# A change to a kernel

A Trainium2 kernel in raw Bass. Each change is traced through the code before it is run; then its result is given, and at the end why.

## The inputs

From the reference program:

~~~python
D_MODEL = 1024
BATCH = 1
SEQ = 128
DEPTH = 1
DEC_BATCH = 1
DEC_SEQ = 512
PAST_LEN = 256
GRID_W = 64
CONV_WIDTH = 512
CONV_K = 3
NA_HEADS = 8
NA_HEAD_DIM = 64
NA_WIDTH = NA_HEADS * NA_HEAD_DIM
WIN_H = 8
WIN_W = 16
COL_BLOCK = 16
COL_BAND = 32
PEER_HEADS = 8
PEER_KEY_DIM = 256
N_KEYS = 128
N_EXPERTS = N_KEYS * N_KEYS
PEER_TOPK = 16
PEER_BLOCK = 128
LN_EPS = 1e-5
NEG_INF = -1e30
ALPHA = (2 * DEPTH) ** 0.25
BETA = (8 * DEPTH) ** -0.25
IN_COLS = 3 * CONV_WIDTH + 3 * NA_WIDTH + 2 * D_MODEL
IN_SPLITS = (CONV_WIDTH, 2 * CONV_WIDTH, 3 * CONV_WIDTH,
             3 * CONV_WIDTH + NA_WIDTH, 3 * CONV_WIDTH + 2 * NA_WIDTH,
             3 * CONV_WIDTH + 3 * NA_WIDTH, 3 * CONV_WIDTH + 3 * NA_WIDTH + D_MODEL)
kernel_name = "hybrid_flow_shortconv_natten_peer_step"
_drawn_inputs = setup_inputs
def setup_inputs(seed: int = 0) -> dict:
    key = jax.random.key(seed)
    ks = jax.random.split(key, 24)
    def nrm(k, shape, s):
        return jax.random.normal(k, shape, jnp.float32) * s
    cache_shape = (DEC_BATCH, DEPTH, PAST_LEN, NA_HEADS, NA_HEAD_DIM)
    return {
        'x_prompt': nrm(ks[0], (BATCH, SEQ, D_MODEL), 1.0),
        'x_sample': nrm(ks[1], (DEC_BATCH, DEC_SEQ, D_MODEL), 1.0),
        'cache_k': nrm(ks[2], cache_shape, 1.0),
        'cache_v': nrm(ks[3], cache_shape, 1.0),
        'c': nrm(ks[4], (DEC_BATCH, D_MODEL), 1.0),
        'c_ctx': nrm(ks[5], (D_MODEL,), 1.0),
        'w_ada': nrm(ks[6], (DEPTH, D_MODEL, 6 * D_MODEL), 0.5 * D_MODEL ** -0.5),
        'b_ada': nrm(ks[7], (DEPTH, 6 * D_MODEL), 0.02),
        'w_in': nrm(ks[8], (DEPTH, D_MODEL, IN_COLS), D_MODEL ** -0.5),
        'conv_w': nrm(ks[9], (DEPTH, CONV_K, CONV_WIDTH), CONV_K ** -0.5),
        'w_conv_out': nrm(ks[10], (DEPTH, CONV_WIDTH, D_MODEL), CONV_WIDTH ** -0.5),
        'w_na_out': nrm(ks[11], (DEPTH, NA_WIDTH, D_MODEL), NA_WIDTH ** -0.5),
        'rpb': nrm(ks[12], (DEPTH, NA_HEADS, 2 * WIN_H - 1, 2 * WIN_W - 1), 0.1),
        'w_o': nrm(ks[13], (DEPTH, D_MODEL, D_MODEL), BETA * D_MODEL ** -0.5),
        'ln1_g': 1.0 + nrm(ks[14], (DEPTH, D_MODEL), 0.02),
        'ln1_b': nrm(ks[15], (DEPTH, D_MODEL), 0.02),
        'w_query': nrm(ks[16], (DEPTH, D_MODEL, PEER_HEADS * PEER_KEY_DIM), D_MODEL ** -0.5),
        'sub_keys': nrm(ks[17], (DEPTH, PEER_HEADS, 2, N_KEYS, PEER_KEY_DIM // 2), (PEER_KEY_DIM // 2) ** -0.5),
        'expert_u': nrm(ks[18], (DEPTH, N_EXPERTS, D_MODEL), D_MODEL ** -0.5),
        'expert_v': nrm(ks[19], (DEPTH, N_EXPERTS, D_MODEL), BETA),
        'ln2_g': 1.0 + nrm(ks[20], (DEPTH, D_MODEL), 0.02),
        'ln2_b': nrm(ks[21], (DEPTH, D_MODEL), 0.02),
    }
def setup_inputs(seed=0):
    import zlib
    import numpy as np
    out = dict(_drawn_inputs(seed))
    spreads = {}
    factors = {'cache_k': 7.762, 'cache_v': 6.773, 'rpb': 64.0, 'ln2_g': 8.702, 'ln2_b': 8.108}
    for name, (base, spread) in spreads.items():
        noise = np.random.default_rng([zlib.crc32(name.encode()), seed]).standard_normal(out[name].shape)
        drawn = base * np.exp(spread * noise) if base else spread * noise
        out[name] = __import__('jax').numpy.asarray(drawn.astype(out[name].dtype))
    for name, factor in factors.items():
        out[name] = (out[name] * factor).astype(out[name].dtype)
    return out
~~~

## The kernel

This version passes the check below. Parts that the changes do not touch are left out, as marked.

~~~python
from contextlib import ExitStack
import numpy as np
import concourse.bass as bass
from concourse import mybir
ALU = mybir.AluOpType
ACT = mybir.ActivationFunctionType
AX = mybir.AxisListType.X
F32 = mybir.dt.float32
U32 = mybir.dt.uint32
P = 128
D = 1024
KD = D // P
CTX, LAT = 128, 512
NT = CTX + LAT
TILES = NT // P
SECTIONS = ((0, CTX), (CTX, LAT))
GRID_W, ROWS = 64, 8
PAST = 256
HEADS, HD = 8, 64
WIN_W, COL_BLOCK, COL_BAND = 16, 16, 32
WIDE = COL_BLOCK + COL_BAND
BLOCKS = GRID_W // COL_BLOCK
RPB_H, RPB_W = 15, 31
PEER_HEADS, TOPK, NKEYS = 8, 16, 128
HK = PEER_HEADS * TOPK
CAND = TOPK * TOPK
KEPT = CAND // 2
GROUP = 8
GROUPS = HK // GROUP
# ... lines 30 to 34 left out
HALF = 512
MERGE = ("gconv", "gna", "branch")
# ... lines 37 to 42 stand in the diff
GATHERED = 3
DTOK = len(DENSE) * P
KEYHALF = NKEYS // 2
STREAM = 2 * NKEYS
RING = 4
BATCH = 8
BY_SCALE = 5
BATCHES = DTOK // BATCH
BAND_START = [min(max(j * COL_BLOCK - WIN_W // 2, 0), GRID_W - COL_BAND) for j in range(BLOCKS)]
MASK_OF = [0, 1, 1, 2]
def window_mask():
    m = np.zeros((P, 3, COL_BAND), np.float32)
    for j in (0, 1, 3):
        for p in range(P):
            q = j * COL_BLOCK + p % COL_BLOCK
            start = min(max(q - WIN_W // 2, 0), GRID_W - WIN_W)
            cols = BAND_START[j] + np.arange(COL_BAND)
# ... lines 60 to 70 left out
        for hf in range(2):
# ... lines 72 to 75 left out
PROJ = (0, 2, 1, 5, 3, 4)
# ... lines 77 to 92 left out
def backbone(nc, x_prompt, x_sample, xT, ck_T, cache_v, c_T, w_ada, b_ada, w_in, convw_T, w_branch,
# ... lines 94 to 96 left out
    mods_d = nc.dram_tensor("mods_d", (2, 6 * D), F32, kind="Internal").ap()
# ... lines 98 to 101 left out
    with ExitStack() as ctx:
        def sem(name):
            return ctx.enter_context(nc.semaphore(name))
        arena = ctx.enter_context(nc.sbuf_tensor("arena", [P, 53184], F32))
        psum = ctx.enter_context(nc.psum_tensor("psum", [P, 8 * HALF], F32))
        def bank(b, n=1):
            return psum[:, b * HALF:(b + n) * HALF]
        YS = bank(6, 2)
        def at(off, *shape):
            n = int(np.prod(shape))
            v = arena[:, off:off + n]
            if len(shape) == 2:
                v = v.rearrange("p (a b) -> p a b", b=shape[1])
            if len(shape) == 3:
                v = v.rearrange("p (a b c) -> p a b c", b=shape[1], c=shape[2])
            return v
        W_AT = [4096 * i for i in range(WSLOTS)] + [31744]
        W, W_FLAT, W_PARTS = [[at(o, *shape) for o in W_AT] for shape in ((KD, HALF), (KD * HALF,), (4, KD * P))]
        UR = [at(12288 + 1024 * i, D) for i in range(GROUP)]
        UT = at(20480, KD, NT)
        Aq, Bk, Cy = at(25600, 4, NT), at(28160, 4, NT), at(30720, 4, NT)
        YNA = [at(33280, 4, CTX), at(33792, 4, LAT)]
# ... lines 124 to 133 left out
        V = [at(17408, 1, HALF), at(33792, TILES - 1, HALF)]
        KTOK = at(17920, HALF)
        S = [[at(12288 + HALF * i, HALF) for i in range(2)], [at(8192 + HALF * i, HALF) for i in range(3)]]
# ... lines 137 to 143 left out
        H = at(25600, KEYHALF, DTOK)
        RINGS = [at(8192 + 1024 * i, D) for i in range(RING)]
        XR = [at(18432, D)] + [at(40960 + 1024 * (e % 2), D) for e in range(1, TILES)]
        U2 = [at(19456, D)] + [at(29696 + 1024 * (e % 2), D) for e in range(1, TILES)]
# ... lines 148 to 157 stand in the diff
        small = [47104]
        def keep(*shape):
# ... lines 160 to 164 left out
        SW = keep(4, NKEYS)
        IDN = keep(P)
        IDXF = keep(2 * PEER_HEADS * TOPK)
        EID, GATE, DOTS = [keep(HK).bitcast(U32)], [keep(HK)], [keep(HK)]
        RIGHT_LOW = at(small[0], HEADS // 2, ROWS, COL_BAND)
        SPREAD = {e: keep(3, P) for e in DENSE}
        EID, GATE, DOTS = EID + [keep(HK).bitcast(U32)], GATE + [keep(HK)], DOTS + [keep(HK)]
        DGATE = {e: at(4 * P + P * d, HK) for d, e in enumerate(DENSE)}
        DOT, NUM = keep(GROUP), [keep(GROUP).bitcast(U32) for _ in range(2)]
# ... lines 174 to 177 left out
        SMAX, TOPS, GSUM = keep(HK), keep(PEER_HEADS, TOPK), keep(PEER_HEADS)
        POS, PA, AF, BF = SW[:, 0, :].bitcast(U32), SW[:, 1, :].bitcast(U32), SW[:, 2, :], SW[:, 3, :]
        SPARE = small[0]
# ... lines 181 to 186 stand in the diff
            if i >= UPPER_UT:
                c, q = divmod(i - UPPER_UT, 4)
                return UT[:, 2 * q:2 * (q + n), c * P:(c + 1) * P]
            off, first, _ = [r for r in UPPER if r[1] <= i][-1]
# ... lines 191 to 225 left out
        q_done, q_out, ss_done, ss_out, topk_step, pick_step, gexp_done = (
            sem("q_done"), sem("q_out"), sem("ss_done"), sem("ss_out"), sem("topk_step"), sem("pick_step"), sem("gexp_done"))
        x1_in, u2_in = [sem(f"x1_in{e}") for e in range(TILES)], sem("u2_in")
        prm2_in, u_land, v_land = sem("prm2_in"), [sem(f"u_land{i}") for i in range(GROUP)], [
            sem(f"v_land{i}") for i in range(GROUP)]
        num_ready, u_free, v_free, dots_out = sem("num_ready"), sem("u_free"), sem("v_free"), sem("dots_out")
        gelu_done, weighed = sem("gelu_done"), sem("weighed")
        fin_step, fsqrt_done = sem("fin_step"), sem("fsqrt_done")
        y_out = sem("y_out")
        ctx_u2_in, late_u2_in = sem("ctx_u2_in"), sem("late_u2_in")
        ring_in, ring_out = [sem(f"ring_in{i}") for i in range(RING)], sem("ring_out")
        dgelu_out, spread_done, spread_out = sem("dgelu_out"), sem("spread_done"), sem("spread_out")
# ... lines 238 to 243 stand in the diff
            slot = n % WSLOTS
# ... lines 245 to 262 left out
        def weights(pe, key):
            pe.wait_ge(w_land[slot_of[key]], landed[key])
            return W[slot_of[key]]
        def merge_weights(pe, kind, s, hf, c):
            if hf == 0:
                weights(pe, (kind, s, 0))
            else:
                pe.wait_ge(part_land[MERGE.index(kind)][c], 16 * (s + 1))
# ... lines 271 to 274 left out
            return PT[0][n] if n < 2 else PT[1][n % 2]
# ... lines 276 to 281 stand in the diff
            return score_load(n) + KEYHALF
        def score_bank(m):
            return bank(m % 4 if m < KEYHALF // 2 else m % 2)
        block = ctx.enter_context(nc.Block())
        @block.sync
        def _(sp):
            sp.wait_ge(cond_in, 48)
            for key in loads:
# ... lines 290 to 321 left out
                elif kind == "gna":
                    sp.dma_start(dst, w_in[8 + key[2]]).then_inc(done, 16)
                elif kind == "branch":
                    sp.dma_start(dst, w_branch[key[2]]).then_inc(done, 16)
                elif kind == "out":
                    sp.dma_start(dst, w_o[key[2]]).then_inc(done, 16)
                else:
                    sp.dma_start(dst, w_query[key[2]]).then_inc(done, 16)
# ... lines 330 to 336 stand in the diff
                sp.dma_start(rows(y_prompt, y_sample, e), X1B[e]).then_inc(y_out, 16)
            sp.wait_ge(store_out[1], 32)
            sp.wait_ge(merge_step, 32)
            sp.dma_start(U2B[1], u2_d[P:2 * P, :]).then_inc(u2_in, 16)
            sp.wait_ge(q_done, 4 * TILES - 3)
            for n in range(STREAM):
# ... lines 343 to 358 stand in the diff
                i += KEYHALF * half
                if n % (STREAM // 2) < KEYHALF:
                    src = expert_uT[i]
                else:
                    src = expert_v[0, (i - KEYHALF) * NKEYS:(i - KEYHALF + 1) * NKEYS, :]
                sp.dma_start(RINGS[n % RING], src).then_inc(ring_in[n % RING], 16)
# ... lines 365 to 369 left out
        def _(pool):
# ... lines 371 to 392 left out
            pool.wait_ge(proj_out, 4)
# ... lines 394 to 427 stand in the diff
            pool.wait_ge(consts_in, 48)
# ... lines 429 to 434 left out
            for i, half in enumerate(RIGHT_HIGH):
                h0 = HEADS // 2 + 2 * i
                for h in (h0, h0 + 1):
                    raw = WB[:, h, :, 0:COL_BAND].rearrange("p (a r) c -> p a r c", a=2)
                    mask = MASK[:, 2:3, :].unsqueeze(1).to_broadcast([P, 2, ROWS // 2, COL_BAND])
                    pool.tensor_tensor(bias_of(h, BLOCKS - 1), raw, mask, ALU.add).then_inc(bias_masked, 1)
            pool.wait_ge(bias_masked, 6)
# ... lines 442 to 459 stand in the diff
                w = weights(pe, ("ada", g))
# ... lines 461 to 472 left out
            def project(s, n):
                w = weights(pe, ("in", s, PROJ[n]))
                values = PROJ[n] == 5
# ... lines 476 to 588 left out
            def attention(lo, hi):
# ... lines 590 to 596 left out
                pe.wait_ge(po_out, outputs_upto(hi - 1))
            def expert_scores(m):
                b = score_bank(m)
                if m >= KEYHALF // 2 + 2:
# ... lines 601 to 606 stand in the diff
                    pe.wait_ge(q_out, 4 * TILES)
# ... lines 608 to 635 left out
            def expert_values(n):
# ... lines 637 to 640 left out
                if n >= KEYHALF and n % 2 == 0:
                    pe.wait_ge(product, BATCHES + (n - KEYHALF) // 2 + 1)
                pe.wait_ge(ring_in[load % RING], 16 * (load // RING + 1))
                for d in range(len(DENSE)):
                    own = H[:, n, d * P:(d + 1) * P] if n < KEYHALF else upper(n - KEYHALF, 1)[:, d, :]
                    for hf in range(2):
# ... lines 647 to 652 stand in the diff
                for hf in range(2):
                    for c in range(4):
                        d = 8 * s + 4 * hf + c
# ... lines 656 to 676 left out
                def turn_u2(e):
# ... lines 678 to 680 left out
                    for k in range(KD):
# ... lines 682 to 687 stand in the diff
                        pe.wait_ge(ln_step, LNS * (e - 2) + 1)
                    for hf in range(2):
                        w = weights(pe, ("out", s, hf))
                        for k in range(KD):
                            mm = pe.matmul(bank(2 * (e % 2) + hf), MT[s][:, k, loc], w[:, k, :], start=k == 0,
# ... lines 693 to 698 stand in the diff
                else:
# ... lines 700 to 712 left out
                for i in range(4 * tiles[0], 4 * tiles[-1] + 4):
                    e, qg = ORDER[i // 4], i % 4
# ... lines 715 to 718 left out
                    for c in range(4):
                        for k in range(KD):
                            mm = pe.matmul(bank(i % 2)[:, c * P:(c + 1) * P], w[:, k, c * P:(c + 1) * P],
                                           UT[:, k, e * P:(e + 1) * P], start=k == 0, stop=k == KD - 1)
                    mm.then_inc(q_done, 1)
                    if i == 4:
# ... lines 725 to 730 stand in the diff
            for n in range(6):
# ... lines 732 to 734 left out
            for m in range(KEYHALF // 2):
                if m in SPREAD_AT:
                    spread(SPREAD_AT[m])
# ... lines 738 to 749 stand in the diff
                act.dma_start(dst, src).then_inc(cond_in, 16)
# ... lines 751 to 841 left out
            def diagonal(n):
# ... lines 843 to 845 left out
                act.activation(DIAG[n % 3], IDN, ACT.Copy, scale=RINV[:, n % 3, 0:1]).then_inc(diag_done, 1)
# ... lines 847 to 852 stand in the diff
                t0, n_tok = SECTIONS[s]
# ... lines 854 to 861 left out
                for i in range(8):
# ... lines 863 to 866 left out
                    src = bank(0, 2).rearrange("p (a b) -> p a b", a=2)[:, :, 0:n_tok]
                    act.activation(SG[s], src, ACT.Sigmoid).then_inc(sig_out, 1)
# ... lines 869 to 874 stand in the diff
                    act.activation(RSTD[:, 0:1], MV[:, 1:2], ACT.Sqrt).then_inc(sqrt_done, 1)
# ... lines 876 to 878 left out
                    act.activation(UT[:, :, e * P:(e + 1) * P], bank(4, 2).rearrange("p (k t) -> p k t", t=P),
                                   ACT.Copy).then_inc(ut_out, 1)
# ... lines 881 to 901 left out
            def deviation(e):
                act.wait_ge(fin_step, FIN * TURN[e] + 6)
                act.activation(RSTD[:, 0:1], MV[:, 1:2], ACT.Sqrt).then_inc(fsqrt_done, 1)
# ... lines 905 to 926 left out
            def lift(i):
# ... lines 928 to 933 left out
                for c in range(2):
                    first = KEYHALF + UPPER_UT + 4 * c
                    dst = UT[:, d:KD:2, c * P + t0:c * P + t0 + BATCH]
# ... lines 937 to 949 left out
            for m in range(KEYHALF // 2):
                if m in SPREAD_AT:
# ... lines 952 to 973 stand in the diff
        def _(dve):
            def statistics(step, base, out):
                for hf in range(2):
                    dve.bn_stats(STAT[:, 6 * hf:6 * hf + 6], out[:, hf * HALF:(hf + 1) * HALF]).then_inc(step, 1)
# ... lines 978 to 1058 left out
            def normalise(n):
# ... lines 1060 to 1065 left out
                for i in range(parts):
                    v = s_buf(n)[:, i * (HALF // parts):(i + 1) * (HALF // parts)]
# ... lines 1068 to 1074 stand in the diff
                dve.wait_ge(u_free, GROUP * g + (HK * e + 2 * GROUP))
                dve.tensor_copy(DOTS[e % 2][:, bass.ds(GROUP * g, GROUP)], DOT).then_inc(dots_out, 1)
                dve.wait_ge(dots_out, GROUPS * e + g + 1)
# ... lines 1078 to 1088 left out
            def route(e, part):
# ... lines 1090 to 1109 left out
                def done(ins):
                    step[0] += 1
                    ins.then_inc(pick_step, 1)
                def settle():
                    dve.wait_ge(pick_step, step[0])
                cands = CANDS[e][:, :, 0:KEPT].rearrange("p h (a b) -> p h a b", b=TOPK)
                eq = EQ[e].rearrange("p h (a b) -> p h a b", b=TOPK)
                pos = POS.rearrange("p (h k) -> p h k", k=TOPK)
# ... lines 1118 to 1124 stand in the diff
                def places(lo):
                    for h in range(PEER_HEADS):
                        done(dve.max_index(pos[:, h, lo:lo + 8], TOPS[:, h, lo:lo + 8], CANDS[e][:, h, 0:KEPT]))
# ... lines 1128 to 1154 left out
                elif part == 3:
# ... lines 1156 to 1165 left out
                    settle()
                    key_numbers(0)
# ... lines 1168 to 1175 stand in the diff
                    done(dve.reciprocal(GSUM, GSUM))
                    settle()
# ... lines 1178 to 1180 left out
            def section(s):
                n_tok = SECTIONS[s][1]
                tiles = (0,) if s == 0 else (1, 2, 3, 4)
                for i in range(8):
# ... lines 1185 to 1187 left out
                    dve.wait_ge(merge_done, d + 1)
                    dve.tensor_tensor(sg, sg, bank(2, 2).rearrange("p (a b) -> p a b", a=2)[:, :, 0:n_tok],
# ... lines 1190 to 1197 stand in the diff
                    dve.wait_ge(wo_done, e + 1)
                    dve.wait_ge(prm_in[s], 80)
# ... lines 1200 to 1202 left out
                    dve.tensor_tensor(xr, bank(2 * (e % 2), 2), PRM[s][0], ALU.mult).then_inc(ln_step, 1)
                    dve.wait_ge(ln_step, base + 1)
                    dve.scalar_tensor_tensor(xr, xb, ALPHA, xr, ALU.mult, ALU.add).then_inc(ln_step, 1)
                    dve.wait_ge(ln_step, base + 2)
                    statistics(ln_step, base + 2, xr)
                    normed(ln_step, base + 2, xr, PRM[s][1], PRM[s][2], sqrt_done, e + 1)
                    dve.wait_ge(ln_step, base + 10)
# ... lines 1210 to 1217 stand in the diff
                if e == 0:
                    dve.wait_ge(ss_done, si + 1)
# ... lines 1220 to 1227 left out
                for lo in (0, 8):
                    for c in range(4):
                        src = sc[:, c * P:(c + 1) * P] if lo == 0 else SW[:, c, :]
                        dve.max(VAL[:, best(c, lo)], src).then_inc(topk_step, 1)
                    dve.wait_ge(topk_step, 20 * si + 4 + 12 * (lo // 8))
                    for c in range(4):
                        src = sc[:, c * P:(c + 1) * P] if lo == 0 else SW[:, c, :]
                        dve.max_index(idx[:, best(c, lo)], VAL[:, best(c, lo)], src).then_inc(topk_step, 1)
                    if lo == 0:
                        for c in range(4):
                            dve.match_replace(SW[:, c, :], VAL[:, best(c, 0)], sc[:, c * P:(c + 1) * P], LOWEST
# ... lines 1239 to 1251 stand in the diff
                dve.wait_ge(fin_step, base + 1)
                dve.scalar_tensor_tensor(x1, x1, ALPHA, y, ALU.mult, ALU.add).then_inc(fin_step, 1)
# ... lines 1254 to 1260 stand in the diff
                end_finish(e)
            def groups(e, lo, hi):
                if lo == hi:
                    return
                with dve.Fori(lo, hi) as g:
                    dot_products(e, g, 0, GROUP)
# ... lines 1267 to 1300 stand in the diff
                d, t0 = divmod(i * BATCH, P)
                keys_i, keys_j = [SPREAD[DENSE[d]][:, n, t0:t0 + BATCH].unsqueeze(2) for n in range(2)]
                full = [P, BATCH, NKEYS]
                dve.wait_ge(ring_out, KEYHALF)
# ... lines 1305 to 1311 left out
                gate = SPREAD[DENSE[d]][:, 2, t0 + BY_SCALE:t0 + BATCH].unsqueeze(2)
# ... lines 1313 to 1315 left out
            def gate_products(i):
                own = H[:, :, i * BATCH:(i + 1) * BATCH]
                src = bank(2 * (i % 2), 2).rearrange("p (t i) -> p i t", i=NKEYS)
                dve.wait_ge(placed, i + 1)
                dve.tensor_tensor(own, src[:, 0:KEYHALF, :], own, ALU.mult).then_inc(product, 1)
            def upper_product(n):
                m = KEYHALF // 2 + n
                own = upper(2 * n, 2)
                dve.wait_ge(dgelu_out, m + 1)
                if n == 0:
                    dve.wait_ge(lifted, BATCHES)
# ... lines 1327 to 1333 stand in the diff
            def gates():
                for i in range(BATCHES):
# ... lines 1336 to 1342 left out
            dve.memset(DOT, 0.0).then_inc(u_free, GROUP)
            dve.wait_ge(u_free, GROUP)
# ... lines 1345 to 1347 left out
            groups(0, *CTX_GROUPS)
# ... lines 1349 to 1354 stand in the diff
            g = 0
            for n, (do, e, part) in enumerate(
                    [(rank_keys, 3, qg) for qg in range(4)] + [(route, 3, part) for part in range(PARTS)]
# ... lines 1358 to 1371 stand in the diff
            dve.wait_ge(late_u2_in, 16)
            groups(2, 0, LAG)
            m = 0
            for n in range(GROUP * (GROUPS - LAG)):
                row_pair(n)
# ... lines 1377 to 1407 stand in the diff
def bias_at():
# ... lines 1409 to 1451 left out
~~~

## The check

Each version is built for the chip and then run in the instruction-level simulator with its race detector on. The run must end, and the outputs must be finite and agree with the reference within bounds. A version can fail by a data race, a semaphore race, a deadlock, NaN or inf, wrong values, a read of memory that it has not written, or a refusal by the build. The simulator fills memory that was never written with NaN and refuses most reads of bytes that still belong to an earlier tile.

## Change 1, to the kernel above

~~~diff
--- before.py
+++ after.py
@@ -37,6 +37,8 @@
 WSLOTS = 3
 QUAD = P // 4
 LAG = 2
+ROUND = 4
+ROUNDS = P // ROUND
 ORDER = (0, 1, 3, 4, 2)
 TURN = {e: n for n, e in enumerate(ORDER)}
 DENSE = (3, 4)
@@ -148,10 +150,10 @@
         CANDS = [at({0: 12288, 2: 25600}.get(e, 41984), PEER_HEADS, CAND) for e in range(TILES)]
         EQ = [at({0: 14336, 1: 28672, 2: 27648}.get(e, 45056), PEER_HEADS, CAND) for e in range(TILES)]
         LATE = {e: at(o, 4, HALF) for e, o in ((1, 26624), (3, 35840), (4, 37888), (2, 39936))}
-        VR = [UR] + [[at(26624 + 1024 * i, D) for i in range(GROUP)]] * (TILES - 1)
+        VR = [at(26624 + 1024 * i, D) for i in range(GROUP)]
         U2B = [at(47104, D), at(44032, D), at(25600, D)]
-        X1B = [at(1024, D)] + [at(37888 + 1024 * (e - 1), D) for e in range(1, TILES)]
-        PRM2 = [[at(2048 + 1024 * i, D) for i in range(3)], [at(34816 + 1024 * i, D) for i in range(3)]]
+        X1B = [at(37888, D)] + [at(37888 + 1024 * (e - 1), D) for e in range(1, TILES)]
+        PRM2 = [at(34816 + 1024 * i, D) for i in range(3)]
         HOT_J, HOT_I = [[at(8192 + 1024 * (i + n), BATCH, NKEYS) for i in (0, 2)] for n in (0, 1)]
         SCORED = [UT[:, 4 * i:4 * i + 4, 2 * P:3 * P] for i in range(2)]
         DIGITS = {e: [at(2 * P * d, HK), at(2 * P * d + P, HK)] for d, e in enumerate(DENSE)}
@@ -181,6 +183,12 @@
         LEFT = keep(HEADS, ROWS, COL_BAND)
         assert small[0] <= 53184, small[0]
         RIGHT_HIGH = [buf[:, :, 0:CTX] for buf in (Aq, Bk)]
+        NUMBERS = [EID[0], EID[1], SPREAD[DENSE[0]][:, 0, :].bitcast(U32)]
+        GATES = [GATE[0], GATE[1], SPREAD[DENSE[0]][:, 1, :]]
+        PICKS = {0: DOTS[1], 2: SPREAD[DENSE[1]][:, 2, :]}
+        BY_PICK = {0: (EID[0], GATE[0]), 2: (SPREAD[DENSE[1]][:, 0, :].bitcast(U32), SPREAD[DENSE[1]][:, 1, :])}
+        COLUMNS = [at(SPARE, KD, P), UT[:, :, 2 * P:3 * P]]
+        Y0 = at(47104, D)
         UPPER = ((0, 0, 32), (41984, 32, 8), (45056, 40, 8), (SPARE, 48, 8))
         UPPER_UT = 56
         def upper(i, n):
@@ -238,6 +246,8 @@
         hot_i, hot_j, hot_gate = sem("hot_i"), sem("hot_j"), sem("hot_gate")
         gated, placed = sem("gated"), sem("placed")
         product, lifted = sem("product"), sem("lifted")
+        zero_set, rank_done, rank_out = sem("zero_set"), sem("rank_done"), sem("rank_out")
+        cols_ready, summed, y0_kept = sem("cols_ready"), sem("summed"), sem("y0_kept")
         loads = weight_loads()
         slot_of, before, last, counts, landed = {}, {}, {}, [0] * (WSLOTS + 1), {}
         for n, key in enumerate(loads):
@@ -276,6 +286,19 @@
         def all_stored(eng):
             eng.wait_ge(store_out[0], 80)
             eng.wait_ge(store_out[1], 48)
+        def columns_of(t, r):
+            return COLUMNS[1 if t or r >= FRONT_ROUNDS else 0]
+        def score_turns(e, late=False):
+            if e == 0:
+                return 0
+            return GROUPS * (e + 1) if e == 2 else GROUPS + FRONT_ROUNDS // 2
+        def round_slots(t, r):
+            if t == 0:
+                turns = GROUPS * (0 if r < FRONT_ROUNDS else 1) + GROUPS
+                return UR, u_land, r % 2 * 4, turns + r // 2 + 1
+            if r % 4 < 2:
+                return UR, u_land, r % 2 * 4, GROUPS * (GATHERED + 1) + r // 4 + 1
+            return VR, v_land, r % 2 * 4, GROUPS + r // 4 + 1
         def score_load(n):
             return STREAM // 2 * (n // KEYHALF) + n % KEYHALF
         def value_load_of(n):
@@ -330,7 +353,7 @@
             def load_x1(e):
                 sp.dma_start(X1B[e], x1_d[e * P:(e + 1) * P, :]).then_inc(x1_in[e], 16)
             def load_norm(s):
-                for dst, src in zip(PRM2[s], (mods_d[s:s + 1, 5 * D:6 * D], ln2_g[0:1, :], ln2_b[0:1, :])):
+                for dst, src in zip(PRM2, (mods_d[s:s + 1, 5 * D:6 * D], ln2_g[0:1, :], ln2_b[0:1, :])):
                     sp.dma_start(dst, src.partition_broadcast(P)).then_inc(prm2_in, 16)
             def store_y(e):
                 sp.wait_ge(fin_step, FIN * (TURN[e] + 1))
@@ -343,16 +366,20 @@
                 if n == RING:
                     sp.wait_ge(q_done, 4 * TILES)
                     all_stored(sp)
-                    load_x1(0)
-                    load_norm(0)
                 if n == KEYHALF:
-                    store_y(0)
                     sp.wait_ge(placed, BATCHES)
                 if n == 2 * KEYHALF + RING:
                     sp.wait_ge(ring_out, 2 * KEYHALF)
+                    load_norm(0)
+                    load_x1(0)
+                if n == STORE_AT:
+                    store_y(0)
                     load_norm(1)
-                    for e in ORDER[1:]:
+                    for e in ORDER[2:]:
                         load_x1(e)
+                if n == STORE_AT + 16:
+                    sp.wait_ge(y_out, 16)
+                    load_x1(ORDER[1])
                 if n >= RING:
                     sp.wait_ge(ring_out, n - RING + 1)
                 half, i = divmod(n, STREAM // 2)
@@ -394,34 +421,72 @@
             pool.dma_start(new_v[0, 0].rearrange("t h d -> t (h d)"), V[0][:, 0, :]).then_inc(cache_out, 16)
             pool.wait_ge(kt_out, 1)
             pool.dma_start(new_k[0, 0].rearrange("t h d -> t (h d)"), KTOK).then_inc(cache_out, 16)
-            def fetch(side, table, b0, source, slots):
+            def fetch(side, table, b0, source, slots, lands):
                 own = slice(b0, b0 + 4)
                 pool.tensor_copy(NUM[side][:, own], source).then_inc(num_ready, 1)
                 pool.wait_ge(num_ready, 1)
                 pool.sem_clear(num_ready)
                 for b in range(b0, b0 + 4):
-                    land = (u_land, v_land)[side][b]
                     pool.indirect_dma_start(slots[b], None, table[0], bass.IndirectOffsetOnAxis(
-                        ap=NUM[side][:, b:b + 1], axis=0)).then_inc(land, 16)
-            def last_values():
-                e = GATHERED - 1
-                pool.wait_ge(u_free, HK * GATHERED + GROUP)
-                with pool.Fori(0, GROUPS // 2) as g:
-                    for k in range(4):
-                        first, b0 = 2 * GROUP * g + 4 * k, 4 * (k % 2)
-                        pool.wait_ge(v_free, 2 * GROUP * g + (HK * e + 4 * k - 4))
-                        fetch(k // 2, expert_v, b0, EID[e % 2][:, bass.ds(first, 4)], UR if k < 2 else VR[e])
+                        ap=NUM[side][:, b:b + 1], axis=0)).then_inc(lands[b], 16)
+            def fetch_round(t, r, first):
+                slots, lands, b0, _ = round_slots(t, r)
+                numbers = BY_PICK[2 * t][0]
+                fetch(0 if slots is UR else 1, expert_v, b0, numbers[:, bass.ds(first, ROUND)], slots, lands)
+            def columns(t, r, first):
+                i = 2 * (r % 4)
+                weights = BY_PICK[2 * t][1][:, bass.ds(first, ROUND)].rearrange("p (a b) -> p a b", b=2)
+                pool.tensor_copy(columns_of(t, r)[:, i:i + 2, QUAD - 1:3 * QUAD - 1:QUAD], weights).then_inc(cols_ready, 1)
+            def front_rounds():
+                pool.wait_ge(rank_out, 2)
+                pool.wait_ge(zero_set, 1)
+                for r in range(FRONT_ROUNDS):
+                    if r >= 2:
+                        pool.wait_ge(summed, r - 1)
+                    fetch_round(0, r, ROUND * r)
+                    columns(0, r, ROUND * r)
+            def gate_rounds():
+                pool.wait_ge(zero_set, 2)
+                for r in range(FRONT_ROUNDS, FRONT_ROUNDS + 4):
+                    if r < FRONT_ROUNDS + 2:
+                        pool.wait_ge(u_free, 2 * HK + 4 * (r - FRONT_ROUNDS) + 4)
+                    else:
+                        pool.wait_ge(summed, r - 1)
+                    fetch_round(0, r, ROUND * r)
+                    columns(0, r, ROUND * r)
+                with pool.Fori(FRONT_ROUNDS // 4 + 1, ROUNDS // 4) as g:
+                    for r in range(4):
+                        pool.wait_ge(summed, 4 * g + (r - 1))
+                        fetch_round(0, FRONT_ROUNDS + r, 4 * ROUND * g + ROUND * r)
+                        columns(0, FRONT_ROUNDS + r, 4 * ROUND * g + ROUND * r)
+            def last_rounds():
+                pool.wait_ge(rank_out, 3)
+                for r in range(4):
+                    if r < 2:
+                        pool.wait_ge(u_free, HK * GATHERED + 4 * (r % 2) + 4)
+                    else:
+                        pool.wait_ge(v_free, HK + 4 * (r % 2) + 4)
+                    fetch_round(1, r, ROUND * r)
+                pool.wait_ge(rank_out, 4)
+                pool.wait_ge(zero_set, 3)
+                for r in range(4):
+                    columns(1, r, ROUND * r)
+                with pool.Fori(1, ROUNDS // 4) as g:
+                    for r in range(4):
+                        pool.wait_ge(summed, 4 * g + (ROUNDS + r - 3))
+                        fetch_round(1, r, 4 * ROUND * g + ROUND * r)
+                        columns(1, r, 4 * ROUND * g + ROUND * r)
             def stretch(n, u=None, v=None):
                 with pool.Fori(0, n) as g:
                     for b0 in (0, 4):
                         if v:
                             e, g0 = v
-                            pool.wait_ge(v_free, GROUP * g + (HK * e + GROUP * g0 + b0 + 4))
-                            fetch(1, expert_v, b0, EID[e % 2][:, bass.ds(GROUP * g + (GROUP * g0 + b0), 4)], VR[e])
+                            pool.wait_ge(v_free, GROUP * g + (GROUP * g0 + b0 + 4))
+                            fetch(1, expert_v, b0, NUMBERS[e][:, bass.ds(GROUP * g + (GROUP * g0 + b0), 4)], VR, v_land)
                         if u:
                             e, g0 = u
                             pool.wait_ge(u_free, GROUP * g + (HK * e + GROUP * g0 + b0 + 4))
-                            fetch(0, expert_u, b0, EID[e % 2][:, bass.ds(GROUP * g + (GROUP * g0 + b0), 4)], UR)
+                            fetch(0, expert_u, b0, NUMBERS[e][:, bass.ds(GROUP * g + (GROUP * g0 + b0), 4)], UR, u_land)
             def routed(e):
                 pool.wait_ge(pick_step, PICKED[e])
             pool.wait_ge(bias_in, 16)
@@ -442,18 +507,19 @@
             off = BAND_START[1]
             mask_bias(WB[:, :, :, off:off + COL_BAND], 0, HEADS, 1)
             stretch(GROUPS - 1, u=(0, 1))
-            pool.wait_ge(u_free, HK + GROUP)
-            stretch(GROUPS, v=(0, 0))
-            pool.wait_ge(v_free, HK + GROUP)
+            front_rounds()
             routed(1)
+            pool.wait_ge(summed, FRONT_ROUNDS)
             stretch(GROUPS, u=(1, 0))
+            gate_rounds()
             routed(2)
+            pool.wait_ge(summed, ROUNDS)
             pool.dma_start(U2B[2], u2_d[2 * P:3 * P, :]).then_inc(late_u2_in, 16)
             stretch(LAG, u=(2, 0))
             pool.wait_ge(ring_out, KEYHALF + 36)
             stretch(GROUPS - LAG, u=(2, LAG), v=(1, 0))
             stretch(LAG, v=(1, GROUPS - LAG))
-            last_values()
+            last_rounds()
         @block.tensor
         def _(pe):
             def ada(g):
@@ -601,6 +667,8 @@
                     pe.wait_ge(dgelu_out, m - 1)
                 elif m >= 4:
                     pe.wait_ge(dgelu_out, m - 3)
+                    if m == KEYHALF // 2:
+                        pe.wait_ge(rank_out, 3)
                 elif m >= 2:
                     pe.wait_ge(ss_out, 4 * (TILES - 1))
                 else:
@@ -647,6 +715,30 @@
                         mm = pe.matmul(bank(2 + 2 * d + hf), own, RINGS[load % RING][:, hf * HALF:(hf + 1) * HALF],
                                        start=n == 0, stop=n == NKEYS - 1)
                 mm.then_inc(ring_out, 1)
+            def rank_numbers(t):
+                pe.wait_ge(pick_step, PICKED[2 * t])
+                pe.transpose(bank(6 if t == 0 else 0)[:, 0:P], PICKS[2 * t], IDN).then_inc(rank_done, 1)
+            def rank_weights(t):
+                pe.wait_ge(weighed, 2 * t + 1)
+                if t == 1:
+                    pe.wait_ge(dgelu_out, KEYHALF)
+                pe.transpose(bank(7 if t == 0 else 1)[:, 0:P], DOTS[0], IDN).then_inc(rank_done, 1)
+            def sum_round(t, r):
+                slots, lands, b0, turns = round_slots(t, r)
+                if r == 0:
+                    pe.wait_ge(rank_out, 2 * t + 2)
+                pe.wait_ge(cols_ready, ROUNDS * t + r + 1)
+                for j in range(ROUND):
+                    pe.wait_ge(lands[b0 + j], 16 * turns)
+                cols, i = columns_of(t, r), 2 * (r % 4)
+                for hf in range(2):
+                    for j in range(ROUND):
+                        first = QUAD * (j % 2) + QUAD - 1 - r
+                        mm = pe.matmul(bank((6 if t == 0 else 0) + hf)[QUAD * j:QUAD * (j + 1), :],
+                                       cols[:, i + j // 2, first:first + QUAD],
+                                       slots[b0 + j][:, hf * HALF:(hf + 1) * HALF],
+                                       start=r == 0, stop=r == ROUNDS - 1, tile_position=(0, QUAD * j))
+                mm.then_inc(summed, 1)
             def section(s):
                 t0, n_tok = SECTIONS[s]
                 tok = slice(t0, t0 + n_tok)
@@ -682,6 +774,9 @@
                         mm = pe.transpose(bank(4, 2)[:, k * P:(k + 1) * P],
                                           U2[e][:, k * P:(k + 1) * P], IDN)
                     mm.then_inc(ut_done, 1)
+                if s == 1:
+                    rank_numbers(0)
+                    rank_weights(0)
                 for e in tiles:
                     loc = slice((e - tiles[0]) * P, (e - tiles[0] + 1) * P)
                     if e >= 3:
@@ -693,6 +788,8 @@
                                            stop=k == KD - 1)
                     mm.then_inc(wo_done, 1)
                     if e > tiles[0]:
+                        for r in range(2 * (e - 2), 2 * (e - 1)):
+                            sum_round(0, r)
                         turn_u2(e - 1)
                 if s == 0:
                     turn_u2(0)
@@ -725,6 +822,8 @@
                         turn_u2(tiles[-1])
                     if i > 4 * tiles[0]:
                         key_scores(i - 1)
+                    if i in FRONT_AT:
+                        sum_round(0, FRONT_AT[i])
                 key_scores(4 * tiles[-1] + 3)
             attention(0, 2)
             section(0)
@@ -738,12 +837,22 @@
                 expert_scores(m)
             for i in range(BATCHES):
                 place(i)
+                if i in GATE_AT:
+                    sum_round(0, GATE_AT[i])
             for n in range(KEYHALF):
                 expert_values(n)
+                if n in STREAM_AT:
+                    sum_round(0, STREAM_AT[n])
+                if n == NUMBERS_AT:
+                    rank_numbers(1)
             for m in range(KEYHALF // 2, KEYHALF):
                 expert_scores(m)
             for n in range(KEYHALF, NKEYS):
                 expert_values(n)
+                if n == WEIGHTS_AT:
+                    rank_weights(1)
+            for r in range(ROUNDS):
+                sum_round(1, r)
         @block.scalar
         def _(act):
             for dst, src in ((CT2, c_T), (SEL, sel_in), (IDN, ident_in)):
@@ -847,6 +956,18 @@
             def weigh(e):
                 act.wait_ge(dots_out, GROUPS * (e + 1))
                 act.activation(DOTS[e % 2], DOTS[e % 2], ACT.Gelu).then_inc(gelu_done, 1)
+            def by_round(v):
+                return v.rearrange("p (r j) -> p j r", j=ROUND)
+            def by_quad(v):
+                return v.rearrange("p (j r) -> p j r", j=ROUND)
+            def take_numbers(t):
+                act.wait_ge(rank_done, 2 * t + 1)
+                act.activation(by_round(BY_PICK[2 * t][0]), by_quad(bank(6 if t == 0 else 0)[:, 0:P]), ACT.Copy
+                               ).then_inc(rank_out, 1)
+            def take_weights(t):
+                act.wait_ge(rank_done, 2 * t + 2)
+                act.activation(by_round(BY_PICK[2 * t][1]), by_quad(bank(7 if t == 0 else 1)[:, 0:P]), ACT.Copy
+                               ).then_inc(rank_out, 1)
             def load_x(e):
                 act.dma_start(XB[min(e, 1)], rows(x_prompt, x_sample, e)).then_inc(xb_in, 16)
             def section(s):
@@ -869,6 +990,9 @@
                 if s == 0:
                     act.wait_ge(cache_out, 32)
                 load_x(s)
+                if s == 1:
+                    take_numbers(0)
+                    take_weights(0)
                 tiles = (0,) if s == 0 else (1, 2, 3, 4)
                 for e in tiles:
                     act.wait_ge(ln_step, LNS * e + 6)
@@ -952,22 +1076,24 @@
                     take_spread(SPREAD_AT[m])
                 if m in EXPONENTS_AT:
                     gate_exponents(EXPONENTS_AT[m])
-                if m == DEVIATION_AT:
-                    deviation(0)
                 expert_gelu(m)
             act.wait_ge(q_done, 4 * TILES)
             for i in range(BATCHES):
                 gate_hot(i)
-                if i == 1:
-                    act.wait_ge(y_out, 16)
                 if i >= 1:
                     lift(i - 1)
             lift(BATCHES - 1)
             weigh(1)
             gate_exponents(2)
+            take_numbers(1)
+            act.wait_ge(summed, ROUNDS)
+            act.activation(Y0, YS, ACT.Copy).then_inc(y0_kept, 1)
             for m in range(KEYHALF // 2, KEYHALF):
+                if m == DEVIATION_AT:
+                    deviation(0)
                 expert_gelu(m)
             weigh(2)
+            take_weights(1)
             for e in (1, 3, 4, 2):
                 deviation(e)
         @block.vector
@@ -1068,7 +1194,7 @@
                     dve.tensor_scalar(v, v, RINV[:, n % 3, i:i + 1], None, ALU.mult).then_inc(norm_done, 1)
             def dot_products(e, g, b0, n):
                 for b in range(b0, b0 + n):
-                    dve.wait_ge(u_land[b], 16 * GROUPS * e + 16 * g + 16)
+                    dve.wait_ge(u_land[b], 16 * g + (16 * score_turns(e) + 16))
                     dve.tensor_tensor_reduce(UR[b], UR[b], U2B[e], 1.0, 0.0, ALU.mult, ALU.add,
                                              DOT[:, b:b + 1]).then_inc(u_free, 1)
             def keep_dots(e, g):
@@ -1118,7 +1244,7 @@
                 smax = SMAX.rearrange("p (h k) -> p h k", k=TOPK)
                 iota = IOTA[:, 0:TOPK].unsqueeze(1).unsqueeze(1).to_broadcast(cube)
                 digits = DIGITS[e] if e in DENSE else (AF, BF)
-                gate = DGATE[e] if e in DENSE else GATE[e % 2]
+                gate = DGATE[e] if e in DENSE else GATES[e]
                 def best(lo):
                     for h in range(PEER_HEADS):
                         done(dve.max(TOPS[:, h, lo:lo + 8], CANDS[e][:, h, 0:KEPT]))
@@ -1168,8 +1294,12 @@
                 elif part == 4:
                     key_numbers(1)
                 else:
-                    if e not in DENSE:
-                        done(dve.scalar_tensor_tensor(EID[e % 2], AF, float(NKEYS), BF, ALU.mult, ALU.add))
+                    if e in PICKS:
+                        done(dve.scalar_tensor_tensor(PICKS[e], AF, float(NKEYS), BF, ALU.mult, ALU.add))
+                        settle()
+                        done(dve.tensor_copy(NUMBERS[e], PICKS[e]))
+                    elif e not in DENSE:
+                        done(dve.scalar_tensor_tensor(NUMBERS[e], AF, float(NKEYS), BF, ALU.mult, ALU.add))
                     dve.wait_ge(gexp_done, TURN[e] + 1)
                     done(dve.tensor_reduce(GSUM, smax, AX, ALU.add))
                     settle()
@@ -1190,8 +1320,6 @@
                                       ALU.mult).then_inc(merge_step, 1)
                     dve.wait_ge(merge_step, 2 * d + 1)
                     dve.tensor_tensor(MT[s][:, i, :], sg[:, 0, :], sg[:, 1, :], ALU.add).then_inc(merge_step, 1)
-                    if s == 1:
-                        values(0, MERGE_ROWS * i, MERGE_ROWS * (i + 1))
                 for e in tiles:
                     base = LNS * e
                     xr, xb, u2 = XR[e], XB[s], U2[e]
@@ -1210,8 +1338,6 @@
                     dve.tensor_tensor(u2, xr, PRM[s][3], ALU.mult).then_inc(ln_step, 1)
                     dve.wait_ge(ln_step, base + 11)
                     dve.tensor_tensor(u2, u2, PRM[s][4], ALU.add).then_inc(ln_step, 1)
-                    if s == 1:
-                        values(0, 8 * MERGE_ROWS + NORM_ROWS * (e - 1), 8 * MERGE_ROWS + NORM_ROWS * e)
             def rank_keys(e, qg):
                 si = 4 * TURN[e] + qg
                 idx = IDXS
@@ -1239,13 +1365,17 @@
                                               ).then_inc(topk_step, 1)
                         dve.wait_ge(topk_step, 20 * si + 12)
             def begin_finish(e):
-                n, prm = TURN[e], PRM2[min(e, 1)]
+                n, prm = TURN[e], PRM2
                 base, x1 = FIN * n, X1B[e]
-                y = bank(2 + 2 * DENSE.index(e), 2) if e in DENSE else YS
+                y = {0: Y0, 1: YS, 2: bank(0, 2), 3: bank(2, 2), 4: bank(4, 2)}[e]
                 if e in DENSE:
                     dve.wait_ge(ring_out, STREAM)
+                elif e == 0:
+                    dve.wait_ge(y0_kept, 1)
+                elif e == 1:
+                    dve.wait_ge(v_free, HK + GROUP)
                 else:
-                    dve.wait_ge(v_free, HK * (e + 1) + GROUP)
+                    dve.wait_ge(summed, 2 * ROUNDS)
                 dve.wait_ge(prm2_in, 48 if n == 0 else 96)
                 dve.wait_ge(x1_in[e], 16)
                 dve.tensor_tensor(y, y, prm[0], ALU.mult).then_inc(fin_step, 1)
@@ -1254,7 +1384,7 @@
                 dve.wait_ge(fin_step, base + 2)
                 statistics(fin_step, base + 2, x1)
             def end_finish(e):
-                n, prm = TURN[e], PRM2[min(e, 1)]
+                n, prm = TURN[e], PRM2
                 normed(fin_step, FIN * n + 2, X1B[e], prm[1], prm[2], fsqrt_done, n + 1)
             def finish(e):
                 begin_finish(e)
@@ -1267,34 +1397,24 @@
                     keep_dots(e, g)
             def weigh(e):
                 dve.wait_ge(gelu_done, e + 1)
-                dve.tensor_tensor(DOTS[e % 2], DOTS[e % 2], GATE[e % 2], ALU.mult).then_inc(weighed, 1)
-            def add_value(e, k, row, land, landed_at):
-                dve.wait_ge(land, landed_at)
-                weight = DOTS[e % 2][:, k:k + 1]
-                if k == 0:
-                    dve.wait_ge(weighed, e + 1)
-                    dve.tensor_scalar(YS, row, weight, None, ALU.mult).then_inc(v_free, 1)
-                else:
-                    dve.wait_ge(v_free, HK * e + GROUP + k)
-                    dve.scalar_tensor_tensor(YS, row, weight, YS, ALU.mult, ALU.add).then_inc(v_free, 1)
-            def values(e, lo, hi):
+                dve.tensor_tensor(DOTS[e % 2], DOTS[e % 2], GATES[e], ALU.mult).then_inc(weighed, 1)
+            def values(lo, hi):
                 for k in range(lo, hi):
                     g, b = divmod(k, GROUP)
-                    add_value(e, k, VR[e][b], v_land[b], 16 * (GROUPS * e + g + 1))
-            def last_values(lo, hi):
-                e = GATHERED - 1
-                for k in range(lo, hi):
-                    g, b = divmod(k % (2 * GROUP), GROUP)
-                    turn = k // (2 * GROUP)
-                    if g == 0:
-                        add_value(e, k, UR[b], u_land[b], 16 * (GROUPS * GATHERED + turn + 1))
+                    weight = DOTS[1][:, k:k + 1]
+                    dve.wait_ge(v_land[b], 16 * (g + 1))
+                    if k == 0:
+                        dve.wait_ge(weighed, 2)
+                        dve.wait_ge(y0_kept, 1)
+                        dve.tensor_scalar(YS, VR[b], weight, None, ALU.mult).then_inc(v_free, 1)
                     else:
-                        add_value(e, k, VR[e][b], v_land[b], 16 * (GROUPS * e + turn + 1))
+                        dve.wait_ge(v_free, GROUP + k)
+                        dve.scalar_tensor_tensor(YS, VR[b], weight, YS, ALU.mult, ALU.add).then_inc(v_free, 1)
+            def zero_columns(columns):
+                dve.memset(columns, 0.0).then_inc(zero_set, 1)
             def choose(e):
                 for qg in range(4):
                     rank_keys(e, qg)
-                    if e == 1:
-                        values(0, HK - RANK_ROWS * (4 - qg), HK - RANK_ROWS * (3 - qg))
                 for part in range(PARTS):
                     route(e, part)
             def hot(i):
@@ -1327,7 +1447,7 @@
                 dve.tensor_tensor(own, own, SCORED[m % 2], ALU.mult).then_inc(product, 1)
             def row_pair(n):
                 g, b = divmod(n, GROUP)
-                values(1, n, n + 1)
+                values(n, n + 1)
                 dot_products(2, LAG + g, b, 1)
                 if b == GROUP - 1:
                     keep_dots(2, LAG + g)
@@ -1349,6 +1469,7 @@
             attention(2, NU)
             groups(0, CTX_GROUPS[1] + (NU - 2) // 4, GROUPS)
             weigh(0)
+            zero_columns(COLUMNS[0])
             section(1)
             choose(1)
             dve.wait_ge(u2_in, 16)
@@ -1358,14 +1479,13 @@
                     + [(rank_keys, 4, qg) for qg in range(4)] + [(route, 4, part) for part in range(PARTS)]
                     + [(rank_keys, 2, qg) for qg in range(4)]):
                 do(e, part)
-                if n == FINISH_AT:
-                    begin_finish(0)
                 if n in DOTS_AFTER:
                     groups(1, g, g + DOTS_AFTER[n])
                     g += DOTS_AFTER[n]
-            end_finish(0)
+            groups(1, g, GROUPS)
+            dve.wait_ge(q_done, 4 * TILES)
+            zero_columns(COLUMNS[1])
             gates()
-            groups(1, g, GROUPS)
             for part in range(PARTS):
                 route(2, part)
             weigh(1)
@@ -1377,31 +1497,34 @@
                 while m < KEYHALF // 2 and PRODUCT_AT + 7 * m // 4 <= n:
                     upper_product(m)
                     m += 1
+                if n == FINISH_AT:
+                    finish(0)
+            zero_columns(COLUMNS[1])
             weigh(2)
-            values(1, GROUP * (GROUPS - LAG), HK)
+            values(GROUP * (GROUPS - LAG), HK)
             finish(1)
-            last_values(0, LAST_ROWS)
             finish(3)
             finish(4)
-            last_values(LAST_ROWS, HK)
             finish(2)
 LNS = 12
 FIN = 10
 SUB_AT = 3 + 5 * PEER_HEADS + 1
 ROUTE_AT = (0, 3 + PEER_HEADS, 3 + 3 * PEER_HEADS, SUB_AT, SUB_AT + 10, SUB_AT + 13, SUB_AT + 17)
 PARTS = len(ROUTE_AT) - 1
-PICKS_OF = [ROUTE_AT[-1] - (1 if e in DENSE else 0) for e in range(TILES)]
+PICKS_OF = [ROUTE_AT[-1] + {0: 1, 1: 0, 2: 1, 3: -1, 4: -1}[e] for e in range(TILES)]
 PICKED = {e: sum(PICKS_OF[a] for a in ORDER[:n + 1]) for n, e in enumerate(ORDER)}
 GATES_AT = 13
 SPREAD_AT = {8: 3, 24: 4}
 EXPONENTS_AT = {3: 3, 18: 4}
 FREED_BY_RANK = {2: 1, 20: 3, 24: 4, 28: 2}
 FREED_BY_ROUTE, FREED_BY_STORE = 6, 10
-DOTS_AFTER = {3: 1, 5: 1, 7: 1, 9: 1, 11: 1, 13: 1, 15: 1, 17: 1, 19: 1, 20: 1, 21: 1, 22: 1, 23: 1}
-PRODUCT_AT, FINISH_AT, DEVIATION_AT = 24, 19, 25
-MERGE_ROWS, NORM_ROWS, RANK_ROWS = 14, 2, 2
-assert 8 * MERGE_ROWS + 4 * NORM_ROWS + 4 * RANK_ROWS == HK
-LAST_ROWS = 104
+DOTS_AFTER = {3: 1, 5: 1, 7: 1, 9: 1, 11: 1, 13: 1, 15: 1, 17: 1, 18: 1, 19: 1, 20: 1, 21: 1, 22: 1, 23: 1}
+PRODUCT_AT, FINISH_AT, DEVIATION_AT = 24, 56, 52
+FRONT_ROUNDS = 8
+FRONT_AT = {5: 6, 7: 7}
+GATE_AT = {i: FRONT_ROUNDS + n for n, i in enumerate(i for i in range(BATCHES) if i % 3 != 2 and i < 24)}
+STREAM_AT = {2 * n: FRONT_ROUNDS + len(GATE_AT) + n for n in range(ROUNDS - FRONT_ROUNDS - len(GATE_AT))}
+NUMBERS_AT, WEIGHTS_AT, STORE_AT = 24, 126, 3 * KEYHALF
 CTX_GROUPS = (4, 7)
 _OUTS = [((1, CTX, D), "y_prompt"), ((1, LAT, D), "y_sample"), ((1, 1, CTX, HEADS, HD), "new_k"),
          ((1, 1, CTX, HEADS, HD), "new_v")]
~~~

### Trace

1. The hunks, in order.
- Constants: `ROUND`=4, `ROUNDS`=32.
- Arena: `VR` becomes one buffer at 26624; `X1B[0]` moves to 37888; there is one `PRM2` at 34816.
- Aliases: `NUMBERS`, `GATES`, `PICKS`, `BY_PICK`, `COLUMNS`, `Y0`.
- Six semaphores, and the helpers `columns_of`, `score_turns`, `round_slots`.
- SP: loads for finish(0) move to n=132, its store to n=192, and tile 1's x1 to n=208.
- Pool: front, gate and last rounds replace the value stretches of e=0 and e=2.
- PE: transposes into banks 6/7 and 0/1; `sum_round` into the same banks.
- ACT: transposed picks are copied out, `Y0` is kept, `deviation(0)` moves, and the `y_out` wait goes.
- DVE: extra pick write, zeroed columns, finish order and constants.

2. Arithmetic of a round. ACT writes token 32j+r to column 4r+j. Pool gathers one expert row per pick partition. Weights go to positions 31 and 63 of columns i, i+1. For j%2=0 the window starts at 31-r and spans 31-r..62-r, so position 31 falls at r and 63 is excluded. For j%2=1 it spans 63-r..94-r, with 63 at r; at r=31 it begins at 32, excluding 31. The rest is zeroed. Output row r of quadrant j is the right token. `start=r == 0` occurs once per bank and quadrant; the Trainium skill says `first_mm` clears a bank × the quadrants written, so four quadrants do not disturb each other. K=128, M=32, N=512 at column tile 32j is legal.

3. Landing counts on `u_land`, in turns of 16. e=0 ends at 16. Front r=0,1 wait 17; r=7 waits 20. e=1 starts with `score_turns`=16+4, so waits 21..36. Round 8 waits 32+4+1=37, round 31 waits 48. e=2 starts at 48 and ends at 64. For t=1, r=0 waits 65, r=28 waits 72. `v_land`: e=1 uses 16, t=1 r=2 waits 17. Every count agrees.

4. Slot reuse. Front round r≥2 waits `summed` r-1, so round r-2, the last user, is done. Front rounds 0 and 1 lose the `u_free` wait; do they overwrite unread rows? `zero_set` 1 comes from DVE after `weigh(0)`, after all e=0 dots: closed. Gate r=8 waits `u_free` 260 (8+256-4), r=9 waits 264. The loop at g=3, r=0 is round 12 and waits 11. Last rounds wait 388, 392 on `u_free` and 132, 136 on `v_free`; the totals are 392 and 136. In the t=1 loop g=1, r=0 is overall round 36 and waits 4+32-3=33, so t=1's round 0, that slot's last user, is finished.

5. Is `EID[0]` overwritten by `take_numbers(0)` while Pool's e=0 gathers still read it? The transpose behind `rank_done` 1 itself waits only for `PICKED[0]`. However, ACT gets there after eight merge sigmoids of section 1, into one `SG[s]` that DVE consumes in its own section(1), which follows `weigh(0)` and all e=0 landings. The precise SG wait is left out; reuse of SG and banks 0..3 requires it. `take_weights(0)` follows `weighed` 1 through PE. `DOTS[1]` (`PICKS[0]`) is rewritten by e=1 dots only after rows gathered after `summed` 8.
`DOTS[1]` during attention: `RIGHT_LOW` spans 1024 words from SPREAD; SPREAD takes 768, `EID[1]` and `GATE[1]` 256, so `DOTS[1]` starts just past it.

6. The e=2 aliases in SPREAD. route(2) runs after `gates()`, whose last product waits `placed` 32; hot vectors and ACT's scaled gates were consumed by then. `PICKS[2]` is plane 2 of tile 4, `NUMBERS[2]` and `GATES[2]` are tile 3's, and `BY_PICK[2]` is tile 4's planes 0 and 1: disjoint. e=0 and e=2 each add one pick, and `PICKS_OF` goes up by one for each: consistent.

7. `COLUMNS[1]` is tile 2's part of UT. DVE waits `q_done` 20 before zeroing. `SCORED` shares it; ACT waits `summed` 32 before m=32. The second memset follows all upper products: the last is at row 24+7*31//4=78 of 112, and each waited for its gelu. t=1 columns wait `zero_set` 3. `COLUMNS[0]` overlies LEFT, dead after attention; its later user, `UPPER` at SPARE, follows the queries, after round 7 at i=7.

8. PSUM. Banks 6/7: round 0 waits `rank_out` 2, so ACT has read both transposes. `YS` for e=1 waits `y0_kept`, after `summed` 32. Bank 0 at n=24: the transpose waits `PICKED[2]`, after every gate product, and m=32 waits `rank_out` 3. Bank 1 at n=126 waits `dgelu_out` 64. Round 0 of t=1 waits `rank_out` 4; finish(2) waits `summed` 64. Tiles 3 and 4 use banks 2..5. Other users of 6/7 in left-out lines cannot be checked, but the earlier version already held `YS` there from section 1 on.

9. Round coverage on PE. Section: e=2,3,4 give 0..5. `FRONT_AT` i=5,7 lies in 4..19 and gives 6,7. `GATE_AT` has 16 indices, rounds 8..23. `STREAM_AT` n=0..14 gives 24..31. All 32 once, in order.

10. Cycle around the stream? route(2) uses H rows 0..15, so it needs values to n=15; the PE meets `PICKED[2]` at n=24. Rounds 24..31 need Pool's gate rounds, which need e=1 dots and `zero_set` 2, both now before `gates()`. Pool's `U2B[2]` covers H rows 0..3; `summed` 32 comes at n=14. `VR` covers rows 4..35; `ring_out` 100 covers them.

11. Cycle at finish(0)? DVE stops at row 56 having done upper products n=0..18 (7*18//4=31, n=19 gives 33). n=18 needs gelu m=50; ACT runs through m=51 before `deviation(0)` at 52. Gelu 51 needs SCORED of n=17, done. Score loads end at 191, before SP's `store_y(0)` at 192. x1 and norm loads at 132 wait `ring_out` 128, so H rows 36..51 are free. Does `X1B[1]` overwrite `X1B[0]`? SP waits `y_out` 16 first. `PRM2` reload follows `fin_step` 10. No cycle.

12. Tail: PE n=126 waits `weighed` 3; DVE gets there with row pairs, products and ACT's `weigh(2)`, none needing n=126. ACT's `take_weights(1)` then precedes `deviation(1)`: fine. The removed ACT `y_out` wait guarded `X1B[0]` at 1024, no longer there. `Y0` at 47104 reuses `U2B[0]`'s bytes, dead since e=0's dots; the keeper lines are left out, but `U2B[0]` already covered the same 1024 words.

13. Weighing: no fault in the printed lines. The riskiest access is ACT overwriting `EID[0]` beneath Pool's gathers, closed by DVE reaching section(1) only after `weigh(0)`. Next is finish(0) between the gelus, closed by products n=0..18 against m=51. The remaining doubt lies in left-out waits. The forecast is a pass.

Verdict before the run: it passes the check (chance of passing: 76 in 100).

### Result

The version passed the check. It also gave the right result on a Trainium2 chip.

## Why change 1 passed

A near version failed with a data race:

~~~text
PsumBankConflict: PSUM bank conflict (core 0): Activation READ(psum) and the earlier PE WRITE(psum) both use PSUM bank 6, partitions 0-31, and nothing orders them: the earlier instruction is PE instruction #1386 and engine Activation is only synchronized with PE instructions through #1385.
Prior Instruction I-3526 :  PE Matmult wait:S[weighed]>=1 out=[dt.float32@psum_set+3200:[[4096, 128], [1, 128]]] in=[dt.float32@arena_set+48128:[[53184, 128], [1, 128]], dt.float32@arena_set+48768:[[53184, 128], [1, 128]]] start_tensor_calc=True stop_tensor_calc=True is_transpose=True tile_size=(128, 128) tile_position=(0, 0)  update:S[rank_done]++1
[cut]
~~~

From that version to this one (the hunks that bear on the fault; 4 others are left out):

~~~diff
--- before.py
+++ after.py
@@ -722,9 +723,9 @@
                 if t == 1:
                     pe.wait_ge(dgelu_out, KEYHALF)
-                pe.transpose(bank(6 if t == 0 else 0)[:, P:2 * P], DOTS[0], IDN).then_inc(rank_done, 1)
+                pe.transpose(bank(7 if t == 0 else 1)[:, 0:P], DOTS[0], IDN).then_inc(rank_done, 1)
             def sum_round(t, r):
                 slots, lands, b0, turns = round_slots(t, r)
                 if r == 0:
-                    pe.wait_ge(rank_out, 2 * t + 1)
+                    pe.wait_ge(rank_out, 2 * t + 2)
                 pe.wait_ge(cols_ready, ROUNDS * t + r + 1)
                 for j in range(ROUND):
@@ -966,5 +967,5 @@
             def take_weights(t):
                 act.wait_ge(rank_done, 2 * t + 2)
-                act.activation(by_round(BY_PICK[2 * t][1]), by_quad(bank(6 if t == 0 else 0)[:, P:2 * P]), ACT.Copy
+                act.activation(by_round(BY_PICK[2 * t][1]), by_quad(bank(7 if t == 0 else 1)[:, 0:P]), ACT.Copy
                                ).then_inc(rank_out, 1)
             def load_x(e):
~~~

The easiest break is between the two t=0 transposes. PE issues `rank_numbers(0)` and then `rank_weights(0)`. The second waits only for `weighed`, not for ACT's copy of the first. ACT reads the numbers after `rank_done` 1, so the weights transpose may write while ACT reads.

This version puts the weights in `bank(7 if t == 0 else 1)[:, 0:P]`, so the two meet in different banks. `take_weights` waits for `rank_done` 2. Round 0 of `sum_round` overwrites both banks only after `rank_out` reaches 2 * t + 2, that is, after both copies.

The near version used `bank(6 if t == 0 else 0)[:, P:2 * P]`. The message's write, `wait:S[weighed]>=1` at psum_set+3200, is that transpose: 3200 = 6 * 512 + 128. ACT was synchronized only through #1385, likely the numbers transpose; the ACT reader is likely `take_numbers(0)`.

The columns are disjoint, but the message's rule is by bank and partitions, and the Trainium skill says the same: a TensorE write and a ScalarE read in one bank × quadrant collide even at disjoint columns. Harm on a chip from the near version was not run. At t=1 the near version's shared bank 0 had `pe.wait_ge(dgelu_out, KEYHALF)` behind ACT's earlier `take_numbers(1)` (not run).

The trace in hindsight. The forecast was right. One reason above is likely false: step 12's, that the bytes of `Y0` are dead since e=0's dots. Step 8 decided it: `rank_out` 2 before round 0, with the transposes in banks 6 and 7. It did not ask whether ACT's read of the first transpose meets PE's second, which only the separate banks prevent, and step 13 ranked other risks higher.

Step 5 rested on a left-out SG wait, and step 8 on unseen users of banks 6/7; the pass shows no fault there in the simulator, and the chip run gave the right result.

Step 12 leaned on `U2B[0]` for `Y0`. By the message's operands, `IDN` likely starts at 48128, so `SW` likely fills 47616 to 48127, inside `Y0`, and `rank_keys` and `route` use `SW` for the later tiles, after e=0's dots. What protects it is `take_numbers(1)`, whose transpose waits for `PICKED[2]`, all picks.

To carry over. When a change adds PE transposes that ACT copies out, check by bank and quadrant, not by column, whether the next PE write waits for ACT's read of the previous one or goes to another bank, and count the copies that the overwriting matmul waits for.
